# A change to a kernel

A Trainium2 kernel in Tile for eight cores. Each change is traced through the code before it is run; then its result is given, and at the end why.

## The inputs

From the reference program:

~~~python
D_MODEL = 1024
BATCH = 1
SEQ = 256
DEPTH = 2
GRID_W = 64
CTX_LEN = 256
HEAD_DIM = 64
D_MIX = D_MODEL
CONV_CH = D_MIX // 4
NA_HEADS = (3 * D_MIX // 8) // HEAD_DIM
NA_DIM = NA_HEADS * HEAD_DIM
SW_HEADS = (D_MIX - CONV_CH - NA_DIM) // HEAD_DIM
SW_KV_HEADS = 2
SW_DIM = SW_HEADS * HEAD_DIM
SW_KV_DIM = SW_KV_HEADS * HEAD_DIM
CONV_WIDTH = 3
NA_WIN_R = 8
NA_WIN_C = 16
NA_QB = 16
NA_KB = NA_QB + NA_WIN_C
SW_RADIUS = 128
SW_BLOCK = 128
ROPE_THETA = 10000.0
D_FF = 2816
N_EXPERTS = 8
TOP_K = 2
D_FF_EXPERT = 3584
N_DENSE = (DEPTH + 1) // 2
N_MOE = DEPTH // 2
EPS = 1e-6
NEG_INF = -1e30
Q_SPLITS = [CONV_CH, 2 * CONV_CH, 3 * CONV_CH, 3 * CONV_CH + NA_DIM]
KV_OFF = 3 * CONV_CH + NA_DIM + SW_DIM
KV_SPLITS = [NA_DIM, 2 * NA_DIM, 2 * NA_DIM + SW_KV_DIM]
KV_WIDTH = 2 * NA_DIM + 2 * SW_KV_DIM
D_IN = KV_OFF + KV_WIDTH
kernel_name = "hybrid_ctxprefix_conv_natten_swa_moe"
_drawn_inputs = setup_float32
def setup_float32(seed: int = 0) -> dict:
    key = jax.random.key(0)
    ks = iter(jax.random.split(key, 24))
    def nrm(shape, scale):
        return jax.random.normal(next(ks), shape, jnp.float32) * scale
    return {
        'x': nrm((BATCH, SEQ, D_MODEL), 1.0),
        'c': nrm((BATCH, D_MODEL), 1.0),
        'ctx': nrm((BATCH, CTX_LEN, D_MODEL), 1.0),
        'c_ctx': nrm((D_MODEL,), 1.0),
        'w_ada': nrm((DEPTH, D_MODEL, 6 * D_MODEL), 0.5 * D_MODEL ** -0.5),
        'b_ada': nrm((DEPTH, 6 * D_MODEL), 0.02),
        'g_norm1': 1.0 + nrm((DEPTH, D_MODEL), 0.02),
        'g_norm2': 1.0 + nrm((DEPTH, D_MODEL), 0.02),
        'w_in': nrm((DEPTH, D_MODEL, D_IN), D_MODEL ** -0.5),
        'conv_w': nrm((DEPTH, CONV_WIDTH, CONV_CH), CONV_WIDTH ** -0.5),
        'na_rpb': nrm((DEPTH, NA_HEADS, 2 * NA_WIN_R - 1, 2 * NA_WIN_C - 1), 0.1),
        'sw_sink': nrm((DEPTH, SW_HEADS), 0.5),
        'g_mix': 1.0 + nrm((DEPTH, D_MIX), 0.02),
        'w_out': nrm((DEPTH, D_MIX, D_MODEL), D_MIX ** -0.5),
        'ffn_w_gate': nrm((N_DENSE, D_MODEL, D_FF), D_MODEL ** -0.5),
        'ffn_w_up': nrm((N_DENSE, D_MODEL, D_FF), D_MODEL ** -0.5),
        'ffn_w_down': nrm((N_DENSE, D_FF, D_MODEL), D_FF ** -0.5),
        'w_router': nrm((N_MOE, D_MODEL, N_EXPERTS), D_MODEL ** -0.5),
        'moe_w_gate': nrm((N_MOE, N_EXPERTS, D_MODEL, D_FF_EXPERT), D_MODEL ** -0.5),
        'moe_w_up': nrm((N_MOE, N_EXPERTS, D_MODEL, D_FF_EXPERT), D_MODEL ** -0.5),
        'moe_w_down': nrm((N_MOE, N_EXPERTS, D_FF_EXPERT, D_MODEL), D_FF_EXPERT ** -0.5),
        'g_final': 1.0 + nrm((D_MODEL,), 0.02),
    }
def setup_float32(seed=0):
    import zlib
    import numpy as np
    out = dict(_drawn_inputs(seed))
    spreads = {}
    factors = {'g_norm1': 3.727,
     'g_norm2': 3.225,
     'na_rpb': 8.0,
     'sw_sink': 8.0,
     'g_mix': 4.162,
     'g_final': 2.737}
    for name, (base, spread) in spreads.items():
        noise = np.random.default_rng([zlib.crc32(name.encode()), seed]).standard_normal(out[name].shape)
        drawn = base * np.exp(spread * noise) if base else spread * noise
        out[name] = __import__('jax').numpy.asarray(drawn.astype(out[name].dtype))
    for name, factor in factors.items():
        out[name] = (out[name] * factor).astype(out[name].dtype)
    return out
def setup_inputs():
    return {k: jnp.asarray(v).astype(jnp.bfloat16) for k, v in setup_float32(0).items()}
~~~

## The kernel

This version passes the check below. Parts that the changes do not touch are left out, as marked.

~~~python
import numpy as np
import ml_dtypes
import concourse.bass as bass
from concourse import mybir
from contextlib import ExitStack
BF = mybir.dt.bfloat16
F16 = mybir.dt.float16
F32 = mybir.dt.float32
I16 = mybir.dt.int16
I32 = mybir.dt.int32
U32 = mybir.dt.uint32
ALU = mybir.AluOpType
# ... lines 13 to 43 left out
def _tables():
# ... lines 45 to 47 left out
    col = (t % 64).astype(np.float32)[:, None] * inv
    tab = np.zeros((2, 128, 516), np.float32)
    tab[0, :, 0:256] = 1.0
    for d in range(128):
        h, i = (d % 64) // 32, d % 16
        ang = (row if h == 0 else col)[:, i]
# ... lines 54 to 76 left out
def kernel(tc, ins, outs):
    nc = tc.nc
    V, S, G, T, Q = nc.vector, nc.scalar, nc.gpsimd, nc.tensor, nc.sync
# ... lines 80 to 84 left out
    with ExitStack() as es:
        cp = es.enter_context(tc.sbuf_pool(name="const", bufs=1))
        wk = es.enter_context(tc.sbuf_pool(name="work", bufs=2))
# ... lines 88 to 90 left out
        es.enter_context(tc.manual_schedule(engines={ET.PE, ET.DVE, ET.Activation, ET.SP}))
# ... lines 92 to 95 left out
        def pst():
            return ps("t", 2)
# ... lines 98 to 112 left out
        def bulk(dst, src, cost=None):
# ... lines 114 to 123 left out
            chunks.append((dma, size))
# ... lines 125 to 129 left out
        S.dma_start(out=ccb[:, 1:2], in_=ins["c_ctx"][:].unsqueeze(1))
# ... lines 131 to 137 left out
        identb, rev, tri, rot = (pk[:, 128 * i:128 * i + 128] for i in range(4))
        rows1 = cp.tile([96, 128], BF, name="rows1")
        S.dma_start(out=rows1[:], in_=ins["b_ada"].rearrange("l (b c) -> (l b) c", c=128))
        rows2 = cp.tile([40, 128], BF, name="rows2")
        S.dma_start(out=rows2[0:16, :], in_=ins["g_norm1"].rearrange("l (b c) -> (l b) c", c=128))
        S.dma_start(out=rows2[16:32, :], in_=ins["g_norm2"].rearrange("l (b c) -> (l b) c", c=128))
        S.dma_start(out=rows2[32:40, :], in_=ins["g_final"].rearrange("(b c) -> b c", c=128))
# ... lines 145 to 156 left out
        rcv_all = wk.tile([128, 2, 8, 256], F16, name="rcv_all", tag="rcv", bufs=1)
# ... lines 158 to 163 left out
        ucv = [cp.tile([32, 258], F16, name=f"ucv{st}") for st in range(2)]
# ... lines 165 to 175 left out
        s1 = (1 - s).with_bounds(min_val=0, max_val=1)
        cex = cp.tile([128, 2], F32, name="cex")
        S.activation(cex[:], ccb[:], ACT.Exp, scale=-1.0)
        V.tensor_scalar_add(cex[:], cex[:], 1.0)
        V.reciprocal(cex[:], cex[:])
        cact = cp.tile([128, 2], F16, name="cact")
        V.tensor_tensor(out=cact[:], in0=cex[:], in1=ccb[:], op=ALU.mult)
# ... lines 183 to 186 left out
        def load_rpb(l, eng, after=None):
            for u, (h, blk) in enumerate(((hA, s), (hA, s1), (hB, s))):
                f = wk.tile([128, 4, 64], BF, name=f"rpf{l}{u}", tag=f"rpf{l}{u}", bufs=1)
                h6 = (h - a * 6).with_bounds(min_val=0, max_val=5)
                off = (h6 * 465 + (6 - 2 * blk) * 31).with_bounds(min_val=0, max_val=5 * 465 + 6 * 31)
# ... lines 192 to 200 left out
        WQ, WK, WC, WV = 0, 128, 256, 352
        def load_win(l):
            w = win[l] = big([128, 8, 480], BF, f"win{l}")
            src = ins["w_in"][l].rearrange("(k p) c -> p k c", p=128)
            def ld(lo, n, off, mx):
                off = off.with_bounds(min_val=0, max_val=mx)
# ... lines 207 to 231 left out
        Q.dma_start(out=mask2[:], in_=d_mask[bass.ds((a * 2 + s).with_bounds(min_val=0, max_val=3), 1)].rearrange("o p (u t) -> p (o u) t", u=2))
        next(w0)
        n_coll = [0]
        def gather(dst, src, rearrange=False):
            n_coll[0] += 1
            with tc.high_priority(), tc.collective(replica_groups=RG, shared_outs=[dst], sems=1, stream=f"s{n_coll[0]}") as cc:
                (r,) = cc.sems
                if rearrange:
                    inc = cc.remote_dma_broadcast_einops(dst, src, remote_sem=r, rearrange="R p S f -> S p R f")
                else:
                    inc = cc.remote_dma_broadcast_einops(dst, src, remote_sem=r, repeat="R p f -> S p R f")
                cc.wait_inc(r, inc, acquire=[dst])
        ada = [cp.tile([128, 48, 2], F32, name=f"ada{l}") for l in range(2)]
# ... lines 245 to 256 left out
        def ada_recv(l, lo, hi, dst):
            n = hi - lo
            if lo or l:
# ... lines 260 to 263 left out
                G.tensor_tensor(out=ada[l][:, lo:hi, :], in0=t[:, 0, :].rearrange("p (n t) -> p n t", t=2),
# ... lines 265 to 268 left out
            V.tensor_tensor(out=ada[l][:, lo:hi, :], in0=red[:],
# ... lines 270 to 282 left out
        for i, h in ((0, hA), (1, hB)):
            G.dma_start(out=sinkb[:, i, :], in_=ins["sw_sink"][:, bass.ds((h - a * 6).with_bounds(min_val=0, max_val=5), 1)].rearrange("l o -> o l").partition_broadcast(128))
        for i, h in ((0, hA), (1, hB)):
            G.dma_start(out=gmb[64 * i:64 * i + 64, :], in_=ins["g_mix"][:, bass.ds((256 + h * 64).with_bounds(min_val=256, max_val=960), 64)].rearrange("l c -> c l"))
# ... lines 287 to 292 left out
        G.tensor_scalar(nsink[:], in0=sinkb[:], scalar1=fsk, scalar2=osk, op0=ALU.mult, op1=ALU.add)
        G.tensor_scalar_mul(nsink[:], nsink[:], -1.0)
        dcw = cp.tile([32, 2, 3, 32], BF, name="dcw")
        for l in range(2):
            for w in range(3):
                G.tensor_scalar(dcw[:, l, w, :], in0=identb[0:32, 0:32], scalar1=cwf[:, l, w:w + 1], scalar2=None, op0=ALU.mult)
# ... lines 299 to 302 left out
        ident = cp.tile([128, 128], F16, name="ident")
# ... lines 304 to 311 left out
        def rstd(mean, n, nm, pool=False):
# ... lines 313 to 316 left out
            else:
                ln = wk.tile([128, n], F32, name="ln" + nm, tag="rst_l", bufs=3)
                S.activation(ln[:], mean, ACT.Ln)
                S.activation(r[:], ln[:], ACT.Exp, scale=-0.5)
            return r
        def sumsq_v(st):
            V.tensor_tensor_reduce(out=junk2, in0=xt[st][:, 0, :], in1=xt[st][:, 0, :], scale=1.0 / 1024, scalar=0.0, op0=ALU.mult, op1=ALU.add, accum_out=ssx[:, st, 0:1])
        def sumsq_s(st):
            S.activation(junk, xt[st][:, 1, :], ACT.Square, scale=1.0 / 32, accum_out=ssx[:, st, 1:2])
        def first_diag(st, between=None):
# ... lines 327 to 330 left out
            d = wk.tile([128, 2, 2, 128], F16, name="fdg", tag="PT", bufs=2)
# ... lines 332 to 336 left out
            for t in range(2):
                V.scalar_tensor_tensor(d[:, t, 1, :], in0=ident[:], scalar=r[:, t:t + 1], in1=d[:, t, 0, :], op0=ALU.mult, op1=ALU.subtract)
# ... lines 339 to 345 left out
        def modulate_first(st, on_act=(1, 3, 5, 7)):
            yi = wk.tile([128, 8, 260], I16, name="yfirst", tag=f"yall{st}", bufs=1)
            y = yi[:].bitcast(F16)
            for k in range(8):
                src = xTp[st][k // 2][:, (k % 2) * 256:(k % 2) * 256 + 256]
                if k in on_act:
                    S.activation(y[:, k, 0:256], src, ACT.Identity, scale=aall[:, k, st:st + 1], bias=ada[0][:, k, st:st + 1])
                else:
                    V.tensor_scalar(y[:, k, 0:256], in0=src, scalar1=aall[:, k, st:st + 1], scalar2=ada[0][:, k, st:st + 1], op0=ALU.mult, op1=ALU.add)
            yy[st] = y
        def own_residual(st):
            pt = pst()
# ... lines 358 to 379 left out
        def norm_rows(st, hl):
            pt = pst()
# ... lines 382 to 384 left out
        def set_shift(l, j):
            t = shc[l, j] = cp.tile([128, 8, 2], F16, name=f"shc{l}{j}")
            G.tensor_copy(t[:], ada[l][:, 8 * j:8 * j + 8, :])
        def shift_cols(l, j, parts, name):
            pt = pst()
# ... lines 390 to 406 left out
        bias = {}
        for u in range(3):
            bias[0, u] = bias[1, u] = bias_pad[u]
        def make_bias(l, units=(0, 1, 2)):
            for u in units:
                half = u % 2
                pt = pst()
                T.matmul(pt[:, 0:256], lhsT=rev, rhs=rpf[l, u][:].rearrange("p r c -> p (r c)"), start=True, stop=True)
                V.scalar_tensor_tensor(bias[l, u][:, 0:256], in0=pt[:, 0:256], scalar=f8, in1=mask2[:, half, :], op0=ALU.mult, op1=ALU.add)
        kT = {}
        vv = {}
        def kv_tiles(l):
            kT[l] = wk.tile([128, 512], F16, name=f"kT{l}", tag="kT", bufs=1)
            vv[l] = wk.tile([128, 4, 128], F16, name=f"vv{l}", tag="vv", bufs=1)
# ... lines 421 to 431 left out
        def put_v(l, st, pv):
            if l == 0:
                S.copy(vv[l][:, 2 * st:2 * st + 2, :], pv[:, 0:256].rearrange("p (t c) -> p t c", t=2))
            else:
                for t in range(2):
                    V.scalar_tensor_tensor(vv[l][:, 2 * st + t, :], in0=pv[:, t * 128:(t + 1) * 128], scalar=rcol[st][:, t:t + 1], in1=bc["v"][:, st, :], op0=ALU.mult, op1=ALU.add)
        def rope_in(l, pt):
            q16 = wk.tile([128, 256], F16, name="q16", tag="q16", bufs=2)
            if l == 0:
                S.copy(q16[:], pt[:, 0:256])
            else:
                V.tensor_tensor(out=q16[:], in0=pt[:, 0:256], in1=Rb[0][:], op=ALU.mult)
            return q16
        def rope_rot(q16):
            pr = pst()
            T.matmul(pr[:, 0:256], lhsT=rot, rhs=q16[:], start=True, stop=True)
            return pr
        def rope_sum(q16, pr, outs_, cols=None):
            t1 = wk.tile([128, 256], F32, name="rt1", tag="rt1", bufs=1)
            t2 = wk.tile([128, 256], F32, name="rt2", tag="rt2", bufs=1)
            if cols is None:
                V.tensor_tensor(out=t1[:], in0=q16[:], in1=cos, op=ALU.mult)
                V.tensor_tensor(out=t2[:], in0=pr[:, 0:256], in1=sin, op=ALU.mult)
            else:
                V.scalar_tensor_tensor(t1[:], in0=q16[:], scalar=cols[0], in1=cos, op0=ALU.add, op1=ALU.mult)
                V.scalar_tensor_tensor(t2[:], in0=pr[:, 0:256], scalar=cols[1], in1=sin, op0=ALU.add, op1=ALU.mult)
            for dst, sl in outs_:
                V.tensor_tensor(out=dst, in0=t1[:, sl], in1=t2[:, sl], op=ALU.add)
        def q_tile(st):
            return wk.tile([128, 256], F16, name="qo", tag=f"qo{st}", bufs=1)
        def q_outs(qo):
            return [(qo[:, i * 128:(i + 1) * 128], bass.ds((blk * 128).with_bounds(min_val=0, max_val=128), 128)) for i, blk in ((0, s), (1, s1))]
        def conv_in(l, st, pc):
# ... lines 465 to 468 left out
            if l:
                h = wk.tile([32, 256], F32, name="cvh", tag="cvy1", bufs=1)
                S.copy(h[:], pc[0:32, 0:256])
                for t_, i in ((e[:, 0, :], 2), (h[:], 0), (e[:, 1, :], 1)):
                    G.tensor_tensor(out=t_, in0=t_, in1=Rb[st][0:32, :], op=ALU.mult)
                    G.tensor_scalar(t_, in0=t_, scalar1=bc["c"][:, i, st:st + 1], scalar2=None, op0=ALU.add)
                G.tensor_tensor(out=u[:, 1:257], in0=h[:], in1=e[:, 0, :], op=ALU.mult)
            else:
                h = wk.tile([32, 256], F32, name="cvh", tag="cvy1", bufs=1)
                S.copy(h[:], pc[0:32, 0:256])
                G.tensor_tensor(out=u[:, 1:257], in0=h[:], in1=e[:, 0, :], op=ALU.mult)
            return pc, u, e
        def conv_taps(l, st, pc, u, e):
# ... lines 482 to 485 left out
            V.tensor_tensor(out=y[:], in0=pc[0:32, 256:512], in1=e[:, 1, :], op=ALU.mult)
# ... lines 487 to 490 left out
        def conv_square(y):
            sq = wk.tile([32, 256], BF, name="cvsq", tag="cvsq", bufs=1)
            S.activation(sq[:], y[:], ACT.Square, scale=1.0 / 16)
# ... lines 494 to 501 left out
        def mixer(l, st, qo, conv, fill):
# ... lines 503 to 507 left out
            pay = payi[:].bitcast(F16)
            po = pss()
            rows = [slice(64, 128) if u == 2 else slice(0, 64) for u in range(3)]
            qc = [slice(128, 256) if u == 1 else slice(0, 128) for u in range(3)]
            pS, P, rs, PT, d = {}, {}, {}, {}, {}
            def scores(u):
                pS[u] = pS[0][:, 256:512] if st == 1 and u == 1 else mm()
                T.matmul(pS[u][:, 0:W], lhsT=qo[rows[u], qc[u]], rhs=kT[l][rows[u], k0:k0 + W], start=True, stop=True)
            def soft(u):
                negm = wk.tile([128, 1], F32, name="negm", tag="negm", bufs=4)
                V.tensor_tensor_reduce(out=spt[u][:, c0:512], in0=pS[u][:, 0:W], in1=bias[l, u] if st == 0 else zb[:, 0:256],
                                       scale=-0.125, scalar=nsink[:, u // 2, l:l + 1], op0=ALU.add, op1=ALU.min, accum_out=negm[:])
                P[u] = wk.tile([128, 516], F16, name="P", tag="P", bufs=3)
                rs[u] = wk.tile([128, 1], F32, name="rs", tag="rs", bufs=4)
                S.activation(P[u][:, 0:W + 1], spt[u][:, c0:513], ACT.Exp, bias=negm[:], scale=-1.0, accum_out=rs[u][:])
            def diag(u):
                ri = wk.tile([128, 1], F32, name="ri", tag="ri", bufs=4)
                V.reciprocal(ri[:], rs[u][:])
                d[u] = wk.tile([128, 128], F16, name="dg", tag="dg", bufs=3)
                V.tensor_scalar_mul(d[u][:], ident[:], ri[:])
            def turn(u, copy=S.copy):
                pT = pst()
                for kt in range(nk):
                    T.matmul(pT[:, kt * 128:(kt + 1) * 128], lhsT=P[u][:, kt * 128:(kt + 1) * 128], rhs=d[u][:], start=True, stop=True)
                if st == 0 and u == 2:
                    PT[u] = wk.tile([128, 768], F32, name="PTR", tag="R", bufs=1)[:, 0:256].bitcast(F16)
                else:
                    PT[u] = wk.tile([128, 512], F16, name="PT", tag="PT", bufs=2)
                copy(PT[u][:, 0:W], pT[:, 0:W])
            def values(u):
                out_ = po2 if u == 2 else po
                for kt in range(nk):
                    T.matmul(out_[rows[u], qc[u]], lhsT=vv[l][:, (kt if st == 0 else 2 + kt), rows[u]], rhs=PT[u][:, kt * 128:(kt + 1) * 128], start=kt == 0, stop=kt == nk - 1)
# ... lines 541 to 581 left out
            S.activation(sq[0:64, :], po[0:64, 0:256], ACT.Square, scale=384 ** -0.5)
# ... lines 583 to 587 left out
            psm = pst()
# ... lines 589 to 591 left out
            S.activation(sq[64:128, 0:128], po2[64:128, 0:128], ACT.Square, scale=384 ** -0.5)
# ... lines 593 to 620 left out
        def own_ada(l, j0, j1):
            G.tensor_copy(adao[l][:, j0:j1, :],
                          ada[l][:].rearrange("p (j f) t -> p j f t", j=6)[:, j0:j1, bass.ds(pid, 1), :].rearrange("p j o t -> p j (o t)"))
        def a_own(l, j, gi, name):
            t = cp.tile([128, 2], F32, name=name)
            G.tensor_scalar(t[:], in0=adao[l][:, j, :], scalar1=1.0, scalar2=gcol[:, gi:gi + 1], op0=ALU.add, op1=ALU.mult)
            return t
        def outproj(l, st, mx, warm=0):
# ... lines 629 to 634 left out
            m16 = mx.bitcast(F16)
# ... lines 636 to 643 left out
            res.append(pc[:, 0:256])
            dummy(warm)
            R = wk.tile([128, 768], F32, name="R", tag="R", bufs=1)
            g1 = adao[l][:, 2, st:st + 1]
            def spread():
                p1 = pst()
                bcast(hl, range(4), p1)
                p2 = pst()
                bcast(hl, range(4, 6), p2)
                for i in range(3):
                    src = (p1, p2)[i // 2][:, 256 * (i % 2):256 * (i % 2) + 256]
                    if l and i == 0:
                        V.tensor_scalar(R[:, 0:256], in0=src, scalar1=g1, scalar2=None, op0=ALU.mult)
                    elif l:
                        S.mul(R[:, 256 * i:256 * i + 256], src, g1)
                    else:
                        S.copy(R[:, 256 * i:256 * i + 256], src)
            spread()
            for g in range(2):
                po = (pst if g and (l or st) else mm)()[:, 0:256]
# ... lines 664 to 669 left out
                res.append(po)
                dummy(warm)
            yield
            om = wk.tile([128, 3, 256], F32, name="om", tag="snd0", bufs=1)
            m_ = [om[:, i, :] for i in range(3)]
            for i in range(2):
                V.tensor_tensor(out=m_[i], in0=res[i], in1=R[:, 256 * i:256 * i + 256], op=ALU.mult)
# ... lines 677 to 680 left out
            V.tensor_tensor(out=m_[2], in0=res[2], in1=R[:, 512:768], op=ALU.mult)
# ... lines 682 to 684 left out
            else:
                V.scalar_tensor_tensor(xres[st][:], in0=m_[2], scalar=g1, in1=xres[st][:], op0=ALU.mult, op1=ALU.add)
            yield
        def send_norm(st, acol):
            yi = wk.tile([128, 260], I16, name="ysrc", tag=f"ysrc{st}", bufs=1)
            y = yi[:].bitcast(F16)
            sq = wk.tile([128, 256], BF, name="xsq", tag="xsq", bufs=1)
            S.activation(sq[:], xres[st][:], ACT.Square, scale=1.0 / 32)
            V.tensor_scalar_mul(y[:, 0:256], xres[st][:], acol)
            pt = pst()
# ... lines 695 to 699 left out
            yy[st] = yai[:].bitcast(F16)
# ... lines 701 to 713 left out
        class Ffn:
            def __init__(self, st, hl):
                self.st, self.hl = st, hl
                self.act = ffn_tmp[:, 1536 + 384 * st:1920 + 384 * st].bitcast(F16).rearrange("p (m t) -> p m t", m=3)
            def gate_up(self, m):
# ... lines 719 to 729 left out
                R = Rb[st]
                g_, e_, u_ = (ffn_tmp[:, 512 * i + 256 * (turn[0] % 2):512 * i + 256 * (turn[0] % 2) + 256] for i in range(3))
                turn[0] += 1
                V.tensor_tensor(out=g_[0:M, :], in0=pg[0:M, 0:256], in1=R[0:M, :], op=ALU.mult)
                S.activation(e_[0:M, :], g_[0:M, :], ACT.Silu, bias=cols[0:M, ig, st:st + 1])
                V.tensor_tensor(out=u_[0:M, :], in0=pu[0:M, 0:256], in1=R[0:M, :], op=ALU.mult)
                yield
                V.scalar_tensor_tensor(self.act[0:M, m, :], in0=u_[0:M, :], scalar=cols[0:M, iu, st:st + 1], in1=e_[0:M, :], op0=ALU.add, op1=ALU.mult)
                yield
            def down(self):
                st = self.st
                snd = wk.tile([128, 8, 256], F16, name="snd", tag=f"snd{st}", bufs=1)
# ... lines 742 to 759 left out
            def reduce(self):
# ... lines 761 to 764 left out
                V.scalar_tensor_tensor(xres[st][:], in0=pa[:, 0:256], scalar=adao[0][:, 5, st:st + 1], in1=xres[st][:], op0=ALU.mult, op1=ALU.add)
        moec = cp.tile([128, 928], I16, name="moec")
        iota0 = moec[:, 0:512].bitcast(F16)
        iota1 = moec[:, 512:768].bitcast(BF)
        onesq = moec[:, 768:896].bitcast(BF)
# ... lines 770 to 779 left out
        def load_piece(q):
            e, j = divmod(q, 3)
            if j < 2:
                gu = piece_tile(q, [128, 4, 896], f"gu{j}")
                for c0, nm in ((0, "moe_w_gate"), (448, "moe_w_up")):
                    src = ins[nm][0, e].rearrange("(k p) f -> p k f", p=128)
                    for h in range(2):
                        bulk(gu[:, 2 * h:2 * h + 2, c0:c0 + 448], src[:, 4 * j + 2 * h:4 * j + 2 * h + 2, :])
                ew[e, j] = gu
            else:
                wd = piece_tile(q, [128, 3, 1024], "wd")
                src = ins["moe_w_down"][0, e]
                if e < NT:
                    load_w3(e)
                for m in range(3):
                    bulk(wd[:, m, :], src[64 + 128 * m:192 + 128 * m, :])
                ew[e, 2] = wd
        def load_pieces(q0, q1):
            for q in range(q0, min(q1, 24)):
                load_piece(q)
        def small(shape, nm, dt=F32):
            return wk.tile(shape, dt, name=nm, tag=nm, bufs=1)
        class Route:
            pass
        route = Route()
        def route_prep():
            route.hl = split(ada[1][:, 24:32, 0], 8, "sh")
            a21 = a_own(1, 4, 3, "a21")[:, 0:1]
            da = cp.tile([128, 136], F32, name="da")
            V.tensor_scalar_mul(da[:, 0:128], identf[:], a21)
            V.tensor_scalar_mul(da[:, 128:136], wrt[:, bass.ds(pid, 1), :].rearrange("p o e -> p (o e)"), a21)
            route.da = da
            route.shr = cp.tile([128, 1024], F16, name="shr")
        def route_rows(hf, pt):
            bcast(route.hl, range(4 * hf, 4 * hf + 4), pt)
            S.copy(route.shr[:, 512 * hf:512 * hf + 512], pt[:])
        def route_consts():
            hl = route.hl
            pt = pst()
            for k in range(8):
                for h in range(2):
                    T.matmul(pt[:, 0:8], lhsT=hl[:, h, k:k + 1].to_broadcast([128, 128]), rhs=wrt[:, k, :], start=k == 0 and h == 0, stop=k == 7 and h == 1)
            route.sw = cp.tile([128, 8], F32, name="swr")
            V.tensor_copy(route.sw[:], pt[:, 0:8])
        def route_land():
            dgf = cp.tile([128, 128], F32, name="dgf")
            V.tensor_scalar_mul(dgf[:], identf[:], gcol[:, 4:5])
            route.dgf = dgf
        def send_tok(diag, extra, nm):
            w = 1 + extra
            pi = wk.tile([128, 256 + 4 * w], I16, name="tsrc" + nm, tag="ysrc0", bufs=1)
            y = pi[:].bitcast(F16)
            sq = wk.tile([128, 256], BF, name="xsq", tag="xsq", bufs=1)
            S.activation(sq[:], xres[0][:], ACT.Square, scale=1.0 / 32)
            pts = [mm(), mm()]
            for t in range(2):
                T.matmul(pts[t][:, 0:128 + extra], lhsT=xres[0][:, t * 128:(t + 1) * 128], rhs=diag, start=True, stop=True)
            for t in range(2):
                T.matmul(pts[t][:, 128 + extra:129 + extra], lhsT=sq[:, t * 128:(t + 1) * 128], rhs=onesb[:], start=True, stop=True)
            for t in range(2):
                if t:
                    S.copy(y[:, t * 128:(t + 1) * 128], pts[t][:, 0:128])
                else:
                    V.tensor_copy(y[:, t * 128:(t + 1) * 128], pts[t][:, 0:128])
                o_ = 256 + 2 * w * t
                if extra:
                    V.tensor_copy(pi[:, o_:o_ + 2 * extra].bitcast(F32), pts[t][:, 128:128 + extra])
                V.tensor_scalar_add(pi[:, o_ + 2 * extra:o_ + 2 * w].bitcast(F32), pts[t][:, 128 + extra:129 + extra], EPS / 8)
            ya = wk.tile([128, 8, 256 + 4 * w], I16, name="tall" + nm, tag="yall0", bufs=1)
            gather(ya[:], pi[:])
            st = small([128, 2, w], "tst" + nm)
            V.tensor_reduce(st[:].rearrange("p t w -> p (t w)"), ya[:, :, 256:256 + 4 * w].bitcast(F32).rearrange("p r c -> p c r"), axis=AX.X, op=ALU.add)
            R = rstd(st[:, :, extra], 2, nm, pool=True)
            return ya[:].bitcast(F16), st, R
        ohs = {}
        def one_hot(e):
            ohs[e] = wk.tile([128, 2, 256], BF, name="oh", tag="P", bufs=3)
            for t in range(2):
                V.tensor_scalar(ohs[e][:, t, :], in0=iota1, scalar1=route.lp[:, t, e:e + 1], scalar2=None, op0=ALU.is_equal)
        def receive_tokens():
# ... lines 860 to 871 stand in the diff
            V.tensor_tensor(out=L[:], in0=st[:, :, 0:8], in1=R[:].unsqueeze(2).to_broadcast([128, 2, 8]), op=ALU.mult)
# ... lines 873 to 878 stand in the diff
            ixf = small([128, 2, 2], "ixf")
# ... lines 880 to 914 stand in the diff
            V.tensor_scalar(g[:, 1, :], in0=route.ex[:], scalar1=0.5, scalar2=0.5, op0=ALU.mult, op1=ALU.add)
            V.tensor_scalar(g[:, 0, :], in0=route.ex[:], scalar1=-0.5, scalar2=0.5, op0=ALU.mult, op1=ALU.add)
        def slots():
            g = route.g
            ap_ = small([128, 2, 8], "apos")
            V.scalar_tensor_tensor(ap_[:], in0=route.lp[:], scalar=-1.0, in1=route.base[:].unsqueeze(1).to_broadcast([128, 2, 8]), op0=ALU.add, op1=ALU.add)
            sj = small([128, 2, 2], "sj")
            for j, e_ in ((0, route.e1), (1, route.e2)):
                m_ = small([128, 2, 8], f"sjm{j}")
                V.tensor_tensor(out=m_[:], in0=ap_[:], in1=e_[:], op=ALU.mult)
                V.tensor_reduce(sj[:, j, :], m_[:], axis=AX.X, op=ALU.add)
            route.sg = wk.tile([128, 4, 256], F16, name="sg", tag="mx0", bufs=1)
            route.gt = [wk.tile([128, 512], F16, name="gtm", tag="PT", bufs=2) for _ in range(2)]
            gu_ = wk.tile([128, 512], F16, name="gtu", tag="R", bufs=1)
            for t, gt in enumerate(route.gt):
                G.tensor_scalar(gt[:], in0=iota0, scalar1=sj[:, 0, t:t + 1], scalar2=g[:, 0, t:t + 1], op0=ALU.is_equal, op1=ALU.mult)
                G.tensor_scalar(gu_[:], in0=iota0, scalar1=sj[:, 1, t:t + 1], scalar2=g[:, 1, t:t + 1], op0=ALU.is_equal, op1=ALU.mult)
                G.tensor_tensor(out=gt[:], in0=gt[:], in1=gu_[:], op=ALU.add)
        def combine(j):
            pt = pst()
            for t in range(2):
                T.matmul(pt[:, t * 128:(t + 1) * 128], lhsT=route.gt[t][:, j * 128:(j + 1) * 128], rhs=ident[:], start=True, stop=True)
            V.tensor_copy(route.sg[:, j, :], pt[:, 0:256])
        banks = []
        def expert_banks():
            for i in range(6):
                b_ = mm() if i < 4 else pss() if i == 4 else wbank
                T.matmul(b_[:], lhsT=zb[:, 0:128], rhs=zb[:], start=True, stop=True)
                banks.append(b_)
        def experts():
            PE_, AC_, DV_ = mybir.EngineType.PE, mybir.EngineType.Activation, mybir.EngineType.DVE
            why = "a count of tokens of one expert, at most all 256 of them"
            whyb = "a sum of counts, at most the 512 slots"
            lb = route.lb
            ysl = lb[:, 0:6144].bitcast(F16).rearrange("p (f c) -> p f c", f=8)
            act2 = [lb[:, 6144 + 1024 * i:7168 + 1024 * i].bitcast(BF).rearrange("p (m c) -> p m c", m=4) for i in range(2)]
            sact = [lb[:, 8192 + 1024 * i:9216 + 1024 * i].bitcast(F16).rearrange("p (m c) -> p m c", m=4) for i in range(2)]
            hgs = [wk.tile([128, 8, 256], BF, name=f"hg{i}", tag=("yall1", "snd1")[i], bufs=1) for i in range(2)]
            rcv = []
            route.rcv = rcv
            regs = {}
            def prep(e):
                n = nc.values_load(route.cnt[0:1, e:e + 1], engines=[PE_, AC_], min_val=1, max_val=256, skip_runtime_bounds_check_because=why)
                base = nc.values_load(route.cnt[0:1, 8 + e:9 + e], engines=[AC_, DV_], min_val=256 if e == 7 else 0, max_val=512, skip_runtime_bounds_check_because=whyb)
                r1 = T.shape_register(e % 4)
                T.move_shape([r1], [[(1, n)]])
                a1, a2 = S.shape_register(2 * (e % 2)), S.shape_register(2 * (e % 2) + 1)
                S.move_shape([a1], [[(1, n)]])
                S.move_shape([a2], [[(1, n), (256, 2)]])
                regs[e] = (r1, a1, a2, base)
            def gather_e(e, part):
                r1, a1, a2, _ = regs[e]
                oh, hg = ohs[e], hgs[e % 2]
                for k2 in part:
                    P = pst()[:].rearrange("p (a c) -> p a c", a=2)
# ... lines 970 to 977 stand in the diff
                hg, act, s_ = hgs[e % 2], act2[e % 2], sact[e % 2]
                Ps = [b_[:].rearrange("p (a c) -> p a c", a=2) for b_ in banks[0:4]]
                where = [(0, 0), (0, 1), (1, 0), (1, 1), (2, 0), (2, 1), (3, 0)]
                for u, (bk, half) in enumerate(where):
                    for k in range(8):
                        T.matmul(Ps[bk][:, half, :].shape_from_register(r1), lhsT=gu[k // 4][:, k % 4, u * 128:u * 128 + 128], rhs=hg[:, k, :].shape_from_register(r1), start=k == 0, stop=k == 7)
                    between(u)
                    if u == 1:
                        S.activation(s_[64:128, 0:2, :].shape_from_register(a2), Ps[0][0:64].shape_from_register(a2), ACT.Silu)
                        S.activation(s_[0:64, 1:3, :].shape_from_register(a2), Ps[0][64:128].shape_from_register(a2), ACT.Silu)
                    if u == 3:
                        S.activation(s_[64:128, 2:4, :].shape_from_register(a2), Ps[1][0:64].shape_from_register(a2), ACT.Silu)
                        S.activation(s_[0:64, 3, :].shape_from_register(a1), Ps[1][64:128, 0, :].shape_from_register(a1), ACT.Silu)
                        V.tensor_tensor(out=act[0:64, 3, :], in0=Ps[1][64:128, 1, :], in1=s_[64:128, 0, :], op=ALU.mult)
                    if u == 5:
                        V.tensor_tensor(out=act[:, 0:2, :], in0=Ps[2], in1=s_[:, 1:3, :], op=ALU.mult)
                    if u == 6:
                        V.tensor_tensor(out=act[:, 2, :], in0=Ps[3][:, 0, :], in1=s_[:, 3, :], op=ALU.mult)
            def down(e, part):
                r1, a1, a2, base = regs[e]
                wd, w3 = ew[e, 2], wd3[e % NT]
                act = act2[e % 2]
                for f2 in part:
                    P = banks[4 + f2 % 2][:].rearrange("p (a c) -> p a c", a=2)
                    for ff in range(2):
                        f = 2 * f2 + ff
                        for i, m in enumerate((3, 0, 1, 2)):
                            w_ = (w3[:] if m == 3 else wd[:, m, :])[:, f * 128:(f + 1) * 128]
                            T.matmul(P[:, ff, :].shape_from_register(r1), lhsT=w_, rhs=act[:, m, :].shape_from_register(r1), start=i == 0, stop=i == 3)
                    dst = ysl[:, 2 * f2:2 * f2 + 2, bass.ds(base, 256)]
                    if f2 % 2:
                        S.copy(dst, P)
                    else:
                        V.tensor_copy(dst, P)
            def send(h):
                if h == 0:
                    both = wk.tile([128, 2, 8, 256], F16, name="mrcv", tag="rcv", bufs=1)
                    rcv.extend(both[:, i] for i in range(2))
# ... lines 1016 to 1023 stand in the diff
                        down(e - 1, (0, 1))
                    if e == 7 and u == 4:
                        down(6, (2, 3))
                gate_up(e, between)
                if e < 7:
                    gather_e(e + 1, (0, 1))
                    if e:
                        down(e - 1, (2,))
                    gather_e(e + 1, (2, 3))
                    if e:
                        down(e - 1, (3,))
                if e > 0 and e - 1 + NT < 8:
                    load_w3(e - 1 + NT)
                load_pieces(NP + 2 * e, NP + 2 * e + 2)
                if e < 6:
                    prep(e + 2)
                    one_hot(e + 2)
                if e == 0:
                    slots()
                if 3 <= e < 7:
                    combine(e - 3)
                if e == 7:
                    send(0)
            down(7, range(4))
            send(1)
        def finish():
            ysum = wk.tile([128, 4, 128], F16, name="ysum", tag="oacc", bufs=1)
            for h in range(2):
                pt = pst()
                for jj in range(2):
                    for r in range(8):
                        T.matmul(pt[:, jj * 128:(jj + 1) * 128], lhsT=route.rcv[h][:, r, jj * 128:(jj + 1) * 128], rhs=ident[:], start=r == 0, stop=r == 7)
                V.tensor_copy(ysum[:, 2 * h:2 * h + 2, :].rearrange("p j f -> p (j f)"), pt[:, 0:256])
            pa = pst()
            for j in range(4):
                T.matmul(pa[:, 0:256], lhsT=ysum[:, j, :], rhs=route.sg[:, j, :], start=j == 0, stop=j == 3)
            V.scalar_tensor_tensor(xres[0][:], in0=pa[:, 0:256], scalar=adao[1][:, 5, 0:1], in1=xres[0][:], op0=ALU.mult, op1=ALU.add)
            ya, _, R = send_tok(route.dgf[:], 0, "f")
            ob = wk.tile([128, 2, 8, 128], BF, name="ob", tag="snd1", bufs=1)
            for t in range(2):
                V.tensor_scalar_mul(ob[:, t], ya[:, :, t * 128:(t + 1) * 128], R[:, t:t + 1])
                Q.dma_start(out=out[0, t * 128:(t + 1) * 128, :], in_=ob[:, t].rearrange("p r c -> p (r c)"))
        def filler(*work):
            todo = list(work)
            def fill(n=1):
                for _ in range(n):
                    if todo:
                        todo.pop(0)()
            fill.rest = lambda: fill(len(todo))
            return fill
        def nothing(n=1):
            pass
        kv_tiles(0)
        dummy(4)
        bps = pst()
        T.matmul(bps[:, 0:96], lhsT=rows1[:], rhs=identb[0:96, 0:96], start=True, stop=True)
        bps2 = pst()
        T.matmul(bps2[:, 0:40], lhsT=rows2[:], rhs=identb[0:40, 0:40], start=True, stop=True)
        sumsq_s(0)
        sumsq_v(0)
        V.tensor_copy(ident[:], identb)
        V.tensor_copy(badaT[:], bps[:, 0:96])
        V.tensor_copy(colsT[:], bps2[:, 0:40])
        d = first_diag(0)
        dummy(3)
        transposes(0, d)
        ada_recv(0, 0, 16, d00)
        V.scalar_tensor_tensor(aall[:], in0=ada[0][:, 8:16, :], scalar=1.0, in1=colsT[:, 0:8].unsqueeze(2).to_broadcast([128, 8, 2]), op0=ALU.add, op1=ALU.mult)
        modulate_first(0)
        pk_ = proj(0, 0, WK, 128)
        sumsq_s(1)
        sumsq_v(1)
        qk = rope_in(0, pk_)
        pq_ = proj(0, 0, WQ, 128)
        qq_ = rope_in(0, pq_)
        prk = rope_rot(qk)
        make_bias(0, (0,))
        d = first_diag(1, lambda: make_bias(0, (1,)))
        rope_sum(qk, prk, [(kT[0][:, 0:256], slice(0, 256))])
        prq = rope_rot(qq_)
# ... lines 1104 to 1125 left out
        def ctx_q():
            pq = proj(0, 1, WQ, 128)
            hold["q"] = q_tile(1)
            for dst, sl in q_outs(hold["q"]):
                V.tensor_copy(dst, pq[:, sl])
# ... lines 1131 to 1141 left out
        gate.append(hold["adasrc"])
# ... lines 1143 to 1162 left out
        def mix_cols():
# ... lines 1164 to 1169 left out
            pt = pst()
# ... lines 1171 to 1209 left out
        gate.append(hold["paid"])
# ... lines 1211 to 1224 left out
        a1 = ada1()
# ... lines 1226 to 1239 left out
        next(a1)
        next(a1)
        next(a1)
# ... lines 1243 to 1273 left out
        gate.append(hold["downed"])
# ... lines 1275 to 1300 left out
        route_rows(1, pst())
# ... lines 1302 to 1306 left out
        V.tensor_tensor(out=kc32[:], in0=pkc[:, 0:256], in1=Rb[1][:], op=ALU.mult)
# ... lines 1308 to 1310 left out
        gate.append(hold["ysent"])
# ... lines 1312 to 1314 left out
        gate.append(hold["paid"])
# ... lines 1316 to 1326 left out
        route.ya, route.st, route.R = send_tok(route.da[:], 8, "m")
# ... lines 1328 to 1332 left out
~~~

## The check

Each version is built for the chip and then run in the instruction-level simulator with its race detector on. The run must end, and the outputs must be finite and agree with the reference within bounds. A version can fail by a data race, a semaphore race, a deadlock, NaN or inf, wrong values, a read of memory that it has not written, or a refusal by the build. The simulator fills memory that was never written with NaN and refuses most reads of bytes that still belong to an earlier tile. Tile gives a tile its slot at its first write; tiles of one tag take their slots in the order in which the code first writes them, while other ready work may be reordered; a deadlock over slots is found when the kernel is built.

## Change 1, to the kernel above

~~~diff
--- before.py
+++ after.py
@@ -860,12 +860,6 @@
             ya, st, R = route.ya, route.st, route.R
             lb = route.lb = wk.tile([128, 10240], I16, name="lb", tag="la", bufs=1)
             G.memset(lb[:], 0)
-            h2f = lb[:, 6144:8192].bitcast(F16).rearrange("p (t r c) -> p t r c", t=2, r=8)
-            h2t = wk.tile([128, 2, 8, 128], BF, name="h2t", tag="snd0", bufs=1)
-            for t in range(2):
-                S.activation(h2f[:, t], ya[:, :, t * 128:(t + 1) * 128], ACT.Copy, scale=R[:, t:t + 1])
-            def turn_tokens(t):
-                V.tensor_tensor(out=h2t[:, t], in0=h2f[:, t], in1=route.shr[:].rearrange("p (r c) -> p r c", c=128), op=ALU.add)
             L = small([128, 2, 8], "L")
             v8 = small([128, 2, 8], "v8")
             ix = small([128, 2, 8], "ix", U32)
@@ -873,6 +867,7 @@
             V.tensor_tensor(out=L[:], in0=L[:], in1=route.sw[:].unsqueeze(1).to_broadcast([128, 2, 8]), op=ALU.add)
             for t in range(2):
                 V.max(out=v8[:, t, :], in_=L[:, t, :])
+            for t in range(2):
                 V.max_index(ix[:, t, :], v8[:, t, :], L[:, t, :])
             d21 = small([128, 2], "d21")
             V.tensor_tensor(out=d21[:], in0=v8[:, :, 1], in1=v8[:, :, 0], op=ALU.subtract)
@@ -880,35 +875,45 @@
             V.tensor_copy(ixf[:], ix[:, :, 0:2])
             e1, e2 = small([128, 2, 8], "e1"), small([128, 2, 8], "e2")
             l1, l2 = small([128, 2, 8], "l1"), small([128, 2, 8], "l2")
-            sl = small([128, 2, 16], "sl", BF)
+            sl = small([128, 2, 8], "sl", BF)
+            sl2 = small([128, 2, 8], "sl2", BF)
             ib = [ixf[:, :, j:j + 1].to_broadcast([128, 2, 8]) for j in range(2)]
             V.tensor_tensor(out=e1[:], in0=iota8, in1=ib[0], op=ALU.is_equal)
             V.tensor_tensor(out=e2[:], in0=iota8, in1=ib[1], op=ALU.is_equal)
-            V.tensor_tensor(out=sl[:, :, 0:8], in0=e1[:], in1=e2[:], op=ALU.add)
+            V.tensor_tensor(out=sl[:], in0=e1[:], in1=e2[:], op=ALU.add)
+            pq = pst()
+            for t in range(2):
+                T.matmul(pq[:, 0:8], lhsT=onesq, rhs=sl[:, t, :], start=t == 0, stop=t == 1)
+            T.matmul(pq[:, 16:24], lhsT=tri, rhs=sl[:, 0, :], start=True, stop=True)
+            T.matmul(pq[:, 24:32], lhsT=onesq, rhs=sl[:, 0, :], start=True, stop=False)
+            T.matmul(pq[:, 24:32], lhsT=tri, rhs=sl[:, 1, :], start=False, stop=True)
             V.tensor_tensor(out=l1[:], in0=iota8, in1=ib[0], op=ALU.is_gt)
             V.tensor_tensor(out=l2[:], in0=iota8, in1=ib[1], op=ALU.is_gt)
-            V.tensor_tensor(out=sl[:, :, 8:16], in0=l1[:], in1=l2[:], op=ALU.add)
-            pq = pst()
-            for t in range(2):
-                T.matmul(pq[:, 0:16], lhsT=onesq, rhs=sl[:, t, :], start=t == 0, stop=t == 1)
-            T.matmul(pq[:, 16:24], lhsT=tri, rhs=sl[:, 0, 0:8], start=True, stop=True)
-            T.matmul(pq[:, 24:32], lhsT=onesq, rhs=sl[:, 0, 0:8], start=True, stop=False)
-            T.matmul(pq[:, 24:32], lhsT=tri, rhs=sl[:, 1, 0:8], start=False, stop=True)
+            V.tensor_tensor(out=sl2[:], in0=l1[:], in1=l2[:], op=ALU.add)
+            pb = banks[4]
+            for t in range(2):
+                T.matmul(pb[:, 0:8], lhsT=onesq, rhs=sl2[:, t, :], start=t == 0, stop=t == 1)
             cnt = small([1, 16], "cnt", I32)
-            turn_tokens(0)
             V.tensor_scalar(cnt[0:1, 0:8], in0=pq[0:1, 0:8], scalar1=1.0, scalar2=None, op0=ALU.max)
-            V.tensor_copy(cnt[0:1, 8:16], pq[0:1, 8:16])
             lp = small([128, 2, 8], "lp")
-            V.scalar_tensor_tensor(lp[:].rearrange("p t e -> p (t e)"), in0=pq[:, 16:32], scalar=1.0,
-                                   in1=sl[:, :, 0:8], op0=ALU.add, op1=ALU.mult)
+            V.scalar_tensor_tensor(lp[:], in0=pq[:, 16:32].rearrange("p (t e) -> p t e", t=2), scalar=1.0,
+                                   in1=sl[:], op0=ALU.add, op1=ALU.mult)
+            V.tensor_copy(cnt[0:1, 8:16], pb[0:1, 0:8])
             base = small([128, 8], "bs")
-            V.tensor_copy(base[:], pq[:, 8:16])
             route.cnt, route.lp, route.base, route.e1, route.e2 = cnt, lp, base, e1, e2
-            one_hot(0)
-            turn_tokens(1)
-            route.h2t = h2t
+            oh = wk.tile([128, 2, 256], BF, name="oh", tag="P", bufs=3)
+            for t in range(2):
+                V.tensor_scalar(oh[:, t, :], in0=iota1, scalar1=lp[:, t, 0:1], scalar2=R[:, t:t + 1], op0=ALU.is_equal, op1=ALU.mult)
+            ohs[0] = oh
+            V.tensor_copy(base[:], pb[:, 0:8])
             ex = route.ex = small([128, 2], "ex")
             S.activation(ex[:], d21[:], ACT.Tanh, scale=0.5)
+        def all_tokens():
+            h2f = route.lb[:, 6144:8192].bitcast(F16).rearrange("p (t r c) -> p t r c", t=2, r=8)
+            h2t = route.h2t = wk.tile([128, 2, 8, 128], BF, name="h2t", tag="snd0", bufs=1)
+            for t in range(2):
+                S.activation(h2f[:, t], route.ya[:, :, t * 128:(t + 1) * 128], ACT.Copy, scale=route.R[:, t:t + 1])
+                V.tensor_tensor(out=h2t[:, t], in0=h2f[:, t], in1=route.shr[:].rearrange("p (r c) -> p r c", c=128), op=ALU.add)
             gates()
         def gates():
             g = route.g = small([128, 2, 2], "gt")
@@ -970,8 +975,18 @@
                     for kk in range(2):
                         k = 2 * k2 + kk
                         for t in range(2):
-                            T.matmul(P[:, kk, :].shape_from_register(r1), lhsT=route.h2t[:, t, k, :], rhs=oh[:, t, :].shape_from_register(r1), start=t == 0, stop=t == 1)
-                    S.activation(hg[:, 2 * k2:2 * k2 + 2, :].shape_from_register(a2), P.shape_from_register(a2), ACT.Copy)
+                            rows = route.h2t[:, t, k, :] if e else route.ya[:, k, t * 128:(t + 1) * 128]
+                            T.matmul(P[:, kk, :].shape_from_register(r1), lhsT=rows, rhs=oh[:, t, :].shape_from_register(r1), start=t == 0, stop=t == 1)
+                    if e:
+                        S.activation(hg[:, 2 * k2:2 * k2 + 2, :].shape_from_register(a2), P.shape_from_register(a2), ACT.Copy)
+                        continue
+                    for kk in range(2):
+                        k = 2 * k2 + kk
+                        col = ada[1][:, 24 + k, 0:1]
+                        if k % 4 == 3:
+                            V.tensor_scalar(hg[:, k, :], in0=P[:, kk, :], scalar1=col, scalar2=None, op0=ALU.add)
+                        else:
+                            S.activation(hg[:, k, :].shape_from_register(a1), P[:, kk, :].shape_from_register(a1), ACT.Identity, bias=col)
             def gate_up(e, between):
                 r1, a1, a2, _ = regs[e]
                 gu = (ew[e, 0], ew[e, 1])
@@ -1016,8 +1031,9 @@
                 gather(rcv[h], ysl[:, :, 256 * h:256 * h + 256], rearrange=True)
             prep(0)
             prep(1)
+            gather_e(0, range(4))
             one_hot(1)
-            gather_e(0, range(4))
+            all_tokens()
             for e in range(8):
                 def between(u):
                     if e and u == (4 if e < 7 else 0):
~~~

### Trace

1. The hunks, in order.
 - `receive_tokens`: the `h2f`/`h2t` work leaves; `max` and `max_index` go into separate loops.
 - `sl` becomes [128,2,8], and new `sl2` [128,2,8] holds the greater-than masks.
 - Counts stay in `pq[:, 0:8]`, prefix positions in `pq[:, 16:32]`; bases move to `banks[4]`, columns 0:8.
 - `cnt`, `lp` and `base` read these. The one-hot of expert 0 is written inline with a multiply by `R`.
 - New `all_tokens` writes `h2f` (in `lb`), `h2t` (tag `snd0`) and calls `gates()`.
 - `gather_e`: expert 0 multiplies `ya` directly and adds the shift column, on VectorE when `k % 4 == 3`, else on ScalarE.
 - Call order becomes prep(0), prep(1), gather_e(0), one_hot(1), all_tokens().

2. Splitting `sl`. Three users of the old 16-column tile remain: counts (`onesq` times `sl[:, t, :]`, 8 columns), positions and `lp`. Row t of `sl` is contiguous and 8 wide, and the output slices `pq[:, 0:8]`, `16:24`, `24:32` have 8 columns. `sl2` is written in full by one VectorE add before its matmuls. `lp` views `pq[:, 16:32]` as (2,8), matching `sl`. These shapes agree.

3. Do the several groups in one bank destroy each other? The order on TensorE is: group 0:8 opened and closed, 16:24 opened and closed, then 24:32 opened and accumulated. The Trainium skill's PSUM page says `first_mm` clears the bits of a whole bank and quadrant but not the data, and TensorE matmuls complete in order. The opening of 24:32 comes after the other groups are closed, and its second matmul directly follows. No partial sum is open when bits are cleared.

4. `pb = banks[4]`. The bank comes from `pss()` in `expert_banks`, which writes all 512 columns with zeros. Whether that call precedes `receive_tokens` is in left-out lines, so nothing is decided from it. If it does, the new matmuls replace columns 0:8 with small finite sums. `down` later rewrites columns 0:n, and if n is below 8 the remaining columns are finite, written data. `cnt[0:1, 8:16]` and `base` are both read from the right columns, and `cnt` is complete before `prep(0)` loads it.

5. Inline one-hot: `iota1` is compared to `lp[:, t, 0:1]` and multiplied by `R[:, t:t + 1]`. `lp` is F32, and `R[:, t:t + 1]` was already used as a ScalarE `scale`. Row p of `oh[:, t, :]` has R at the token's position, zero elsewhere. The product with `ya[:, k, t*128:(t+1)*128]` gives feature c of rank k on partition c, slot on the column. Scaling by R inside the one-hot equals scaling the token, with one bf16 rounding, about 0.2 to 0.4 percent, on one expert. The shift is then `ada[1][:, 24 + k, 0:1]`, the same vector that `route_prep` splits for `shr`. Feature k*128+c on partition c matches. An F16 stationary with a BF moving operand: `ucv` and `dcw` are also F16 and BF, but their matmul is left out; both are 2-byte and no stated rule refuses the pair.

6. `all_tokens` comes after gather 0. `h2f` occupies `lb[:, 6144:8192]`, the same bytes as `act2[0]` and `act2[1]`. `gate_up(0)` writes `act2[0]` only after the VectorE adds that read `h2f`, issued earlier on the same engine; the dependency tracker covers the accesses in one tile. `h2t` is first read by `gather_e(1, ...)`, after its write. Expert 0 does not read `h2t`, since `rows` picks `ya` when `e` is 0. `gates()` needs `route.ex`, set at the end of `receive_tokens`, so its input exists.

7. Slots. `oh` for expert 0 and `ohs[1]` take two of three slots of tag `P`. `hg0` uses `yall1`, distinct from `yall0` that holds `ya`. `h2t` takes `snd0` later than before, but no new tile in that tag comes between in the printed lines. No slot cycle appears.

8. The new evacuation for e = 0. `P = pst()[:]...` is a fresh PSUM tile per k2, viewed as [128,2,256]. The writes are `T.matmul(P[:, kk, :].shape_from_register(r1), ...)` with `T.move_shape([r1], [[(1, n)]])`, so each half gets columns 0:n only. ScalarE reads `P[:, kk, :].shape_from_register(a1)`, also [(1, n)]: exactly what was written. For k = 0, 1 and 2 write and read widths agree.

9. Trip k2 = 1, kk = 1, k = 3. The line is `V.tensor_scalar(hg[:, k, :], in0=P[:, kk, :], scalar1=col, ...)`, with no shape register, so it reads 256 columns per partition, bank columns 256 to 511. The matmuls wrote 256 to 256+n-1. With 256 tokens and top-2 of 8 experts, the average is 512/8 = 64 per expert. With n = 64, columns 320 to 511 are read unwritten by this tile: 192 columns, 768 bytes per partition. The last trip k2 = 3, k = 7 repeats it. Only n = 256, every token choosing expert 0, would close the gap.

10. Could anything else have written those columns under this tile? `pst()` is `ps("t", 2)`, a tile taken anew on each call. Its bytes were last written by earlier users such as `pq` or a previous `P`. There is no zero matmul and no memset on it. In contrast, VectorE's full-width reads `Ps[2]`, `Ps[1][64:128, 1, :]` and the `down` reads of `banks[4]` and `banks[5]` use tiles that `expert_banks` fills completely with `T.matmul(b_[:], lhsT=zb[:, 0:128], rhs=zb[:], ...)`. That initialisation does not reach the `t` tag. The old `gather_e` read with `a2` = [(1, n), (256, 2)], so it stayed in the written columns.

11. Would those columns harm the numbers? Later matmuls read `hg[:, k, :].shape_from_register(r1)`, only n columns, so the extra columns of `hg` do not reach the output. The arithmetic survives; the access itself is what the check refuses, as it reads bytes of an earlier tile.

12. Weighing. Layout, groups and ordering close in steps 2 to 7. Step 9 is met on every schedule with n below 256, in the first expert's gather and before any output. The forecast is a refused read of bytes that still belong to an earlier PSUM tile. The residual doubt is whether the memory check sees the register shape at run time.

Verdict before the run: it reads memory that it has not written, or goes out of bounds (chance of passing: 10 in 100).

### Result

The version read memory that it had not written, or went out of bounds.

~~~text
concourse.bass_interp.WorkerFailure: Worker process crashed during simulation: 1 (exit code 1), 2 (exit code 1), 3 (exit code 1), 4 (exit code 1), 5 (exit code 1), 6 (exit code 1), 7 (exit code 1), 8 (exit code 1)
Worker 1 raised RuntimeError: Attempt to read data for psum tensor ps_t_2085 (id: 131) accessed memory that's potentially conflicting with
- ps_t_1787 (line 93, id: 112)
(The other workers' errors are in this exception's `raised`, and on stderr.)
~~~

## Trying a fix

Step 9 found it: `ps_t_2085` is the `P` of expert 0's gather, read 256 columns wide by `V.tensor_scalar` for `k % 4 == 3`, and `ps_t_1787` is the earlier tag `t` tile under its unwritten columns. ScalarE's `a1` already limits the read to n.

~~~diff
--- before.py
+++ after.py
@@ -984,8 +984,5 @@
                         k = 2 * k2 + kk
                         col = ada[1][:, 24 + k, 0:1]
-                        if k % 4 == 3:
-                            V.tensor_scalar(hg[:, k, :], in0=P[:, kk, :], scalar1=col, scalar2=None, op0=ALU.add)
-                        else:
-                            S.activation(hg[:, k, :].shape_from_register(a1), P[:, kk, :].shape_from_register(a1), ACT.Identity, bias=col)
+                        S.activation(hg[:, k, :].shape_from_register(a1), P[:, kk, :].shape_from_register(a1), ACT.Identity, bias=col)
             def gate_up(e, between):
                 r1, a1, a2, _ = regs[e]
~~~

All eight evacuations of expert 0 now read n columns, the width that the matmuls with `r1` wrote, and `gate_up` reads only those n columns of `hg`. No tile, slot or register is added. What remains are faults that the crash may have hidden: the rounding of `R` into the bf16 one-hot, the F16 and bf16 operand pair, and the bases in `banks[4]`. Each looks sound in the printed lines, so a pass is likely. Chance of passing: 84 in 100.

The patched version passed the check.

The patched version passed, which confirms that the full-width read was the fault and that no other fault stops the simulator; it was not run on a chip. The patch cures it: each read ends where the matmuls ended. It gives up VectorE's share of expert 0, the evacuations for k = 3 and k = 7. The other place to mend was the `V.tensor_scalar` itself, with a bound of n on its read; the printed code uses shape registers only on TensorE and ScalarE, so whether VectorE can take one is open. The message names no instruction, but the patch changes only the evacuations for k = 3 and k = 7 and the refusal is gone, so `ps_t_2085` is the `P` of one of them.

## Why change 1 failed

The rule comes from the check's own terms: most reads of bytes that still belong to an earlier tile are refused, VectorE's full-width read among them, whether or not their values are used later. Before the change every `P` was evacuated through `a2`, n columns of both halves, so the read had the matmuls' width.

On a chip the extra columns would hold stale data added to `col`, and would land in `hg` beyond n. The later matmuls read `hg[:, k, :].shape_from_register(r1)`, so by the code only the checker objects (not run on a chip).

The trace in hindsight. The forecast was right, for the real cause. Step 9 decided it; with the assumed n = 64, its 192 columns or 768 bytes per partition recount correctly. One detail is false: step 10 names `pq` or a previous `P` as the last writer of the unwritten columns. The printed matmuls write only columns 0:32 of `pq`, and an earlier `P` of expert 0 gets the same n columns of each half, so neither wrote columns 256+n to 511. The owner is an older tile; the message gives only `ps_t_1787`, which fits the tag but not a printed name. Step 4 left the order of `expert_banks` and `receive_tokens` to left-out lines; as the build got past `pb = banks[4]`, the list was filled by then. The result settles step 12's doubt: the check does see the register's shape at run time. The pass of the patched version supports steps 2 to 7 as far as the simulator goes.

To carry over. When the width of the matmuls into a PSUM tile comes from a shape register, check that every engine's read stays within that width, or that something fills the rest of what it reads first.
